# A change to a kernel

A Trainium2 kernel in Tile. Each change is traced through the code before it is run; then its result is given, and at the end why.

## The inputs

From the reference program:

~~~python
D_MODEL = 2048
BATCH = 1
SEQ = 256
DEPTH = 1
D_A = D_MODEL // 2
D_B = D_MODEL // 2
D_C = D_MODEL // 2
GROUP = 128
N_GROUPS_B = D_B // GROUP
CHUNK = 128
CONV_A = 3
CONV_C = 31
N_BRANCH = 3
D_FF = -(-8 * D_MODEL // (3 * 256)) * 256
LN_EPS = 1e-5
DEEPNORM_ALPHA = (2 * DEPTH) ** 0.25
DEEPNORM_BETA = (8 * DEPTH) ** -0.25
D_IN = 3 * D_A + 2 * D_B + 2 * D_C + N_BRANCH * D_MODEL
SPLITS = (D_A, 2 * D_A, 3 * D_A, 3 * D_A + D_B, 3 * D_A + 2 * D_B,
          3 * D_A + 2 * D_B + D_C, 3 * D_A + 2 * D_B + 2 * D_C)
kernel_name = "hybrid_gated_conv_sgu_conformer_deepnorm"
_first_inputs = setup_inputs
_narrow_inputs = setup_inputs
~~~

The reference program's inputs, by name, type and shape:

~~~text
x: float32 [1, 256, 2048]
ln_in_g: float32 [2048]
ln_in_b: float32 [2048]
w_in: float32 [1, 2048, 13312]
gate_bias: float32 [1, 6144]
conv_a_w: float32 [1, 3, 1024]
sg_ln_g: float32 [1, 1024]
sg_ln_b: float32 [1, 1024]
sg_w: float32 [1, 8, 128, 128]
sg_b: float32 [1, 8, 128]
cc_conv_w: float32 [1, 31, 1024]
cc_conv_b: float32 [1, 1024]
cc_ln_g: float32 [1, 1024]
cc_ln_b: float32 [1, 1024]
w_branch: float32 [1, 3, 1024, 2048]
w_out: float32 [1, 2048, 2048]
ln_mix_g: float32 [1, 2048]
ln_mix_b: float32 [1, 2048]
w_ffn_in: float32 [1, 2048, 11264]
w_ffn_out: float32 [1, 5632, 2048]
ln_ffn_g: float32 [1, 2048]
ln_ffn_b: float32 [1, 2048]
~~~

## The kernel

This version passes the check below. Parts that the changes do not touch are left out, as marked.

~~~python
from contextlib import ExitStack
import concourse.bass as bass
import concourse.tile as tile
from concourse import bass_utils, mybir
from concourse.masks import make_identity
from concourse._compat import with_exitstack
F32 = mybir.dt.float32
F32R = mybir.dt.float32r
BF16 = mybir.dt.bfloat16
AF = mybir.ActivationFunctionType
ALU = mybir.AluOpType
P = 128
D = 2048
S = 256
NT = S // P
DA = D // 2
KC = 31
KA = 3
DFF = 5632
EPS = 1e-5
ALPHA = 2.0 ** 0.25
NW = 512
KT = 2
RAW_BUFS = 4
SPLIT_BUFS = 7
DMA_AHEAD = 5
SPLIT_AHEAD = 3
DEFER = 2
BACKGROUND = 2
WARM = 16
SKEW = 5
POOL_SPLIT = (0,)
ACT_BLOCKS = (3, 2)
SKEW_IN = 4
SKEW_OUT = 6
# ... lines 36 to 41 stand in the diff
OFF_BU, OFF_BV = 3 * DA, 4 * DA
OFF_CA, OFF_CG = 5 * DA, 6 * DA
OFF_G = 7 * DA
@with_exitstack
def trunk_kernel(ctx: ExitStack, tc: tile.TileContext, x, ln_in_g, ln_in_b, w_in, gate_bias,
                 conv_a_w, sg_ln_g, sg_ln_b, sg_w, sg_b, cc_conv_w, cc_conv_b, cc_ln_g, cc_ln_b,
                 w_branch, w_out, ln_mix_g, ln_mix_b, w_ffn_in, w_ffn_out, ln_ffn_g, ln_ffn_b, out):
    nc = tc.nc
    PSUM = bass.MemoryType.PSUM
    const = ctx.enter_context(tc.tile_pool(name="const", bufs=1))
    wp = ctx.enter_context(tc.tile_pool(name="wp", bufs=SPLIT_BUFS))
    act = ctx.enter_context(tc.tile_pool(name="act", bufs=1))
    tmp = ctx.enter_context(tc.tile_pool(name="tmp", bufs=8))
    small = ctx.enter_context(tc.tile_pool(name="small", bufs=4))
    halves = [ctx.enter_context(tc.tile_pool(name=f"ps_half{i}", bufs=4, space=PSUM)) for i in range(2)]
    def acc_bank():
        return halves[0].tile([P, NW], F32, name="acc")
    def tp_bank():
        return blocks(halves[1].tile([P, NW], F32, name="acc"))
    x2d = x.rearrange("b s d -> (b s) d")
    out2d = out.rearrange("b s d -> (b s) d")
    def cols(j, w=NW):
        return slice(j * w, (j + 1) * w)
    def new_tmp():
        return tmp.tile([P, NW], F32, name="tmp")
    def blocks(ap):
        return ap.rearrange("p (b d) -> p b d", d=P)
    plan = []
    chunk = {}
    def add_chunk(key, src, n0, kt0, nk):
        chunk[key] = (len(plan), nk)
        for k in range(0, nk, KT):
            r0 = (kt0 + k) * P
            plan.append(src[r0:r0 + KT * P, n0:n0 + NW].rearrange("(k p) n -> p k n", p=P))
    block = {}
    fast = set()
    def add_block(key, src, n0, kt0, nk, pairs=0):
        rest = nk - 2 * pairs
        lead = min(LEAD, rest)
        steps, k = [("one", 2 * pairs + q) for q in range(lead)], 2 * pairs + lead
        for i in range(pairs):
            steps.append(("pair", i))
            upto = 2 * pairs + lead + (rest - lead) * (i + 1) // pairs
            steps.extend(("one", q) for q in range(k, upto))
            k = upto
        steps.extend(("one", q) for q in range(k, nk))
        block[key] = []
        for kind, q in steps:
            ks = (q,) if kind == "one" else (2 * q, 2 * q + 1)
            block[key].append((kind, q, len(plan)))
            if kind == "pair":
                fast.add(len(plan))
            for kk in ks:
                r0 = (kt0 + kk) * P
                plan.append(src[r0:r0 + P, n0:n0 + 2 * NW].rearrange("p (n c) -> p n c", c=NW))
    raw_t, split_t = {}, {}
    state = {"dma": 0, "split": 0}
    background = []
    def split_tile(t, n=KT):
        hi = wp.tile([P, KT, NW], F32R, name="whi")[:, 0:n, :]
        nc.scalar.copy(out=hi, in_=t)
        lo = wp.tile([P, KT, NW], F32R, name="wlo")[:, 0:n, :]
        nc.vector.tensor_tensor(out=lo, in0=t, in1=hi.bitcast(F32), op=ALU.subtract)
# ... lines 105 to 111 stand in the diff
        if ADDER:
            nc.gpsimd.dma_start(out=b12, in_=b22, accum_op=ALU.add)
        else:
            add(b12, b12, b22)
        add(ts[:, 1, :], ts[:, 0, :], b22)
        second = split_tile(t1)
        if ADDER:
            nc.scalar.copy(out=ts[:, 2, :], in_=ts[:, 1, :])
            nc.gpsimd.dma_start(out=ts[:, 2, :], in_=b21, accum_op=ALU.add)
        else:
            add(ts[:, 2, :], ts[:, 1, :], b21)
        low = split_tile(ts[:, 0:2, :])
        first = split_tile(t0)
        last = split_tile(ts[:, 2:3, :], 1)
# ... lines 126 to 137 left out
            hi = wp.tile([P, KT, NW], F32R, name="whi")
# ... lines 139 to 147 left out
        t = wp.tile([P, KT, NW], F32, name="wraw", bufs=RAW_BUFS)
# ... lines 149 to 154 left out
    def pump(i):
# ... lines 156 to 158 left out
            load_one()
        while state["split"] < min(len(plan), i + 1 + SPLIT_AHEAD) and may_split():
            split_one()
        for _ in range(min(BACKGROUND, len(background))):
            background.pop(0)()
    def mm_tile(ps, xh, xl, t, k, hi, lo, kk, first, last):
        ts = cols(t, P)
        nc.tensor.matmul(ps, lhsT=xh[:, k, ts], rhs=hi[:, kk, :], start=first, stop=False)
        nc.tensor.matmul(ps, lhsT=xh[:, k, ts], rhs=lo[:, kk, :], start=False, stop=False)
# ... lines 168 to 180 stand in the diff
        ps = [acc_bank() for _ in range(NT)]
        n = nk // KT
        for i in range(n + skew):
            if i < n:
                pump(first_tile + i)
            for t, ii in ((0, i), (1, i - skew)):
                if not 0 <= ii < n:
                    continue
                hi, lo = split_t[first_tile + ii]
                for kk in range(KT):
                    k = ii * KT + kk
                    mm_tile(ps[t], xh, xl, t, k, hi, lo, kk, k == 0, k == nk - 1)
                if ii == n - 1:
                    if t == NT - 1:
                        halves.reverse()
                    evac(t, ps[t])
            clock[0] += 1
            run_deferred()
        for i in range(n):
            split_t.pop(first_tile + i)
    def product(ps, a, b, first, last):
        (ah, al), (bh, bl) = a, b
        nc.tensor.matmul(ps, lhsT=ah, rhs=bh, start=first, stop=False)
        nc.tensor.matmul(ps, lhsT=ah, rhs=bl, start=False, stop=False)
        nc.tensor.matmul(ps, lhsT=al, rhs=bh, start=False, stop=last)
    def gemm_block(key, xs, evac, combos=None):
        steps = block[key]
# ... lines 208 to 214 stand in the diff
            return combos[0][:, c, i, :], combos[1][:, c, i, :]
        for s_, (kind, q, tile_) in enumerate(steps):
            pump(tile_)
            b = split_t.pop(tile_)
            first, last = s_ == 0, s_ == len(steps) - 1
            if kind == "one":
                hi, lo = b
                for i, ((t, n), ps) in enumerate(outs.items()):
                    product(ps, a_of(q, t), (hi[:, n, :], lo[:, n, :]), first, last)
                    if last:
                        evac(i, t, n, ps, adds.get((t, n)))
            else:
                if q == 0:
                    shared = [halves[1].tile([P, NW], F32, name="acc") for _ in range(4)]
                p1, p5, p6, p7 = shared
                st, sp = q == 0, q == pairs - 1
                product(outs[0, 1], a_of(2 * q + 1, 0), b["b21"], first, last)
                product(outs[0, 0], c_of(q, 3), b["b22"], first, last)
                product(p5, c_of(q, 0), b["t1"], st, sp)
                product(p6, c_of(q, 1), b["t2"], st, sp)
                product(p1, a_of(2 * q, 0), b["b11"], st, sp)
                product(p7, c_of(q, 2), b["t3"], st, sp)
                product(outs[1, 1], a_of(2 * q + 1, 1), b["t4"], first, last)
                if sp:
                    c1, u, r, v, w = (new_tmp() for _ in range(5))
                    nc.scalar.copy(out=c1, in_=p1)
                    nc.vector.tensor_tensor(out=u, in0=p6, in1=c1, op=ALU.add)
                    nc.vector.tensor_tensor(out=r, in0=p5, in1=u, op=ALU.subtract)
# ... lines 243 to 250 stand in the diff
        for b in range(4):
            nc.tensor.transpose(out=tp[:, b, :], in_=src[:, b, :], identity=ident)
        return tp
    def split_to(dst, b0, t, src):
        h = dst[0][:, b0:b0 + 4, cols(t, P)]
        nc.scalar.copy(out=h, in_=src)
        nc.vector.tensor_tensor(out=dst[1][:, b0:b0 + 4, cols(t, P)], in0=src, in1=h.bitcast(F32),
                                op=ALU.subtract)
    def mean_rstd(stats, mv=None, rs=None):
        if mv is None:
            mv = small.tile([P, 2], F32, name="mv")
        nc.vector.bn_aggr(out=mv, in_=stats)
        r = small.tile([P, 1], F32, name="ve")
        nc.gpsimd.tensor_scalar(out=r, in0=mv[:, 1:2], scalar1=EPS, scalar2=None, op0=ALU.add)
        if rs is None:
            rs = small.tile([P, 1], F32, name="rstd")
        nc.gpsimd.tensor_tensor(out=rs, in0=r, in1=mhalf, op=ALU.pow)
        return mv[:, 0:1], rs
    def stats_tile(name, n):
        return [small.tile([P, n, 6], F32, name=f"{name}{t}", bufs=1) for t in range(NT)]
    wi = w_in[0]
    BR_A, BR_B, BR_C = 0, 1, 2
# ... lines 273 to 282 stand in the diff
    for nm, off in (("bv", OFF_BV), ("bu", OFF_BU)):
# ... lines 284 to 295 stand in the diff
            if f + 1 == f1:
                add_chunk(("fg", f), w_ffn_in[0], f * NW, 0, 16)
                add_chunk(("fu", f), w_ffn_in[0], DFF + f * NW, 0, 16)
                continue
            if f == 0:
                add_chunk(("fg", 0), w_ffn_in[0], 0, 0, 16)
                add_chunk(("fg", 1), w_ffn_in[0], NW, 0, 16)
            else:
                add_block(("fg", f), w_ffn_in[0], f * NW, 0, 16, S_PAIRS)
            add_block(("fu", f), w_ffn_in[0], DFF + f * NW, 0, 16, S_PAIRS)
        nk = (f1 - f0) * 4
        add_block(("fo", f0, 0), w_ffn_out[0], 0, f0 * 4, nk, H_PAIRS)
        if f1 * NW < DFF:
            add_block(("fo", f0, 1), w_ffn_out[0], 2 * NW, f0 * 4, nk, H_PAIRS)
        else:
            for j in (2, 3):
                add_chunk(("fo", f0, j), w_ffn_out[0], j * NW, f0 * 4, nk)
# ... lines 313 to 319 stand in the diff
    def load_x(t):
        for c0, c1 in ((0, 2 * NW), (2 * NW, 3 * NW), (3 * NW, 4 * NW)):
            nc.sync.dma_start(out=xt[t][:, c0:c1], in_=x2d[cols(t, P), c0:c1])
    load_x(0)
    load_one()
    load_x(1)
    load_one()
    ln_rows = xpool.tile([32, P], F32, name="ln_rows")
    rows = xpool.tile([64, P], F32, name="rows")
    cwrows = xpool.tile([KC + KA, DA], F32, name="cwrows")
    sgw = xpool.tile([P, 8, P], F32, name="sgw")
# ... lines 331 to 338 left out
    mv_in = [const.tile([P, 2], F32, name=f"mvin{t}") for t in range(NT)]
    rs_in = [const.tile([P, 1], F32, name=f"rsin{t}") for t in range(NT)]
    prm = const.tile([P, 96], F32, name="prm")
    PR_ING, PR_INB, PR_MG, PR_MB, PR_SGB, PR_CB, PR_CLG, PR_CLB = 0, 16, 32, 48, 64, 72, 80, 88
# ... lines 343 to 349 left out
    tp = tp_bank()
    nc.tensor.transpose(out=tp[:, 0, 0:32], in_=ln_rows, identity=ident[0:32, 0:32])
    nc.scalar.copy(out=prm[:, 0:32], in_=tp[:, 0, 0:32])
    def norm_transposed(dst, q, t, src, mu, rs, pg, pb, out_xhat, act=2, y=None):
        nc.vector.tensor_scalar(out=out_xhat, in0=src, scalar1=mu, scalar2=rs,
                                op0=ALU.subtract, op1=ALU.mult)
        tp = transpose4(blocks(out_xhat))
        y = blocks(new_tmp()) if y is None else y
        for b in range(4):
            g, bb = pcol(pg, 4 * q + b), pcol(pb, 4 * q + b)
            if b < act:
                nc.scalar.activation(out=y[:, b, :], in_=tp[:, b, :], func=AF.Identity, scale=g, bias=bb)
            else:
                nc.vector.tensor_scalar(out=y[:, b, :], in0=tp[:, b, :], scalar1=g, scalar2=bb,
                                        op0=ALU.mult, op1=ALU.add)
# ... lines 365 to 371 stand in the diff
            nc.vector.bn_stats(out=st[:, q, :], in_=xt[t][:, cols(q)])
# ... lines 373 to 379 stand in the diff
    x_norm(0, 1)
    split_one()
    x_norm(0, 2)
    x_ms.append(x_stats(1))
    for t, q in ((1, 0), (0, 3), (1, 1), (1, 2), (1, 3)):
        x_norm(t, q)
    for r0, n, src in ((PR_MG, 16, ln_mix_g[0]), (PR_MB, 16, ln_mix_b[0]), (PR_CB, 8, cc_conv_b[0]),
                       (PR_CLG, 8, cc_ln_g[0]), (PR_CLB, 8, cc_ln_b[0])):
        nc.sync.dma_start(out=rows[r0 - 32:r0 - 32 + n, :], in_=src.rearrange("(r p) -> r p", p=P))
    nc.sync.dma_start(out=rows[PR_SGB - 32:PR_SGB - 24, :], in_=sg_b[0])
    nc.sync.dma_start(out=cwrows[0:KC, :], in_=cc_conv_w[0])
    nc.sync.dma_start(out=cwrows[KC:KC + KA, :], in_=conv_a_w[0])
    nc.sync.dma_start(out=sgw, in_=sg_w[0].rearrange("g t s -> t g s"))
# ... lines 393 to 399 stand in the diff
        nc.tensor.transpose(out=tp[:, 0, 0:64], in_=rows, identity=ident[0:64, 0:64])
        nc.vector.tensor_copy(out=prm[:, 32:96], in_=tp[:, 0, 0:64])
        for b0 in range(0, 8, 2):
            tp = tp_bank()
            for b in range(2):
                nc.tensor.transpose(out=tp[:, b, 0:KC + KA], in_=cwrows[:, cols(b0 + b, P)],
                                    identity=ident[0:KC + KA, 0:KC + KA])
# ... lines 407 to 422 stand in the diff
            sig[t] = new_tmp()
            nc.scalar.activation(out=sig[t], in_=ps, func=AF.Sigmoid)
        gemm(("cg", j), xT, evac_cg, skew=SKEW_IN if j == 0 else 0)
        def evac_ca(t, ps):
            y = new_tmp()
            nc.vector.tensor_tensor(out=y, in0=ps, in1=sig[t], op=ALU.mult)
            def later():
                if t == 0:
                    st["pad"] = brp.tile([P, 4, KC - 1 + S], F32, name="pad", bufs=2)
                    nc.vector.memset(st["pad"][:, :, 0:KC - 1], 0.0)
                tp = transpose4(blocks(y))
                nc.scalar.copy(out=st["pad"][:, :, KC - 1 + t * P:KC - 1 + (t + 1) * P], in_=tp)
                if t == NT - 1:
                    queue_conv(st["pad"])
            defer(later)
        def queue_conv(pad):
            def tap(q, b):
                if q == 0 and b == 0:
                    st["cv"] = brp.tile([P, 4, S], F32, name="cv", bufs=2)
                cv, w_ = st["cv"], cw[:, 4 * j + b, q:q + 1]
# ... lines 443 to 448 left out
            def back():
                if not cc_tok:
                    cc_tok.extend(brp.tile([P, DA], F32, name="tok", bufs=2) for _ in range(NT))
                for t in range(NT):
                    tp = transpose4(st["cv"][:, :, cols(t, P)])
                    dst = cc_tok[t][:, cols(j)]
# ... lines 455 to 463 left out
    def finish_c(y):
        for t in range(NT):
            mu, rs = mean_rstd(cc_stats[t])
            nc.vector.tensor_scalar(out=cc_tok[t], in0=cc_tok[t], scalar1=mu, scalar2=rs,
                                    op0=ALU.subtract, op1=ALU.mult)
        for b0 in range(0, 8, 2):
            tp = tp_bank().rearrange("p (b t) d -> p b (t d)", b=2)
            for b in range(2):
                for t in range(NT):
                    nc.tensor.transpose(out=tp[:, b, cols(t, P)], in_=cc_tok[t][:, cols(b0 + b, P)],
                                        identity=ident)
            z, sg = new_tmp().rearrange("p (b s) -> p b s", b=2), new_tmp().rearrange("p (b s) -> p b s", b=2)
            for b in range(2):
                nc.vector.tensor_scalar(out=z[:, b, :], in0=tp[:, b, :], scalar1=pcol(PR_CLG, b0 + b),
                                        scalar2=pcol(PR_CLB, b0 + b), op0=ALU.mult, op1=ALU.add)
            nc.scalar.activation(out=sg, in_=z, func=AF.Sigmoid)
            nc.vector.tensor_tensor(out=z, in0=z, in1=sg, op=ALU.mult)
            h = y[0][:, b0:b0 + 2, :]
            nc.scalar.copy(out=h, in_=z)
# ... lines 483 to 489 stand in the diff
            nc.scalar.copy(out=vt[t, j], in_=ps)
            nc.vector.bn_stats(out=bst[t][:, j, :], in_=vt[t, j])
        gemm(("bv", j), xT, evac_bv)
    def norm_v(t, j, mu, rs):
        v = vt[t, j]
        return [lambda: nc.vector.scalar_tensor_tensor(out=v, in0=v, scalar=mu, in1=b_ln[0][:, cols(j)],
                                                       op0=ALU.subtract, op1=ALU.mult),
                lambda: nc.vector.scalar_tensor_tensor(out=v, in0=v, scalar=rs, in1=b_ln[1][:, cols(j)],
                                                       op0=ALU.mult, op1=ALU.add)]
    b_ms = [mean_rstd(bst[t]) for t in range(NT)]
    background[:0] = [f for j in range(2) for t in range(NT) for f in norm_v(t, j, *b_ms[t])]
    yb = new_y()
    for j in range(2):
        def evac_bu(t, ps, j=j):
            u = new_tmp()
            nc.scalar.copy(out=u, in_=ps)
# ... lines 506 to 512 stand in the diff
                                                   scalar=pcol(PR_SGB, 4 * j + b), in1=u[:, cols(b, P)],
                                                   op0=ALU.add, op1=ALU.mult)
                defer(lambda: split_to(yb, 4 * j, t, transpose4(blocks(u))), 3)
# ... lines 516 to 603 stand in the diff
        cwx.close()
        ffp = ctx.enter_context(tc.tile_pool(name="ffp", bufs=1))
# ... lines 606 to 660 stand in the diff
            cs = R[t][:, cols(j)]
            nc.vector.scalar_tensor_tensor(out=cs, in0=cs, scalar=ALPHA, in1=gj, op0=ALU.mult, op1=ALU.mult)
# ... lines 663 to 674 stand in the diff
        nc.scalar.activation(out=a, in_=c, func=AF.Sigmoid)
        nc.vector.tensor_tensor(out=a, in0=c, in1=a, op=ALU.mult)
# ... lines 677 to 694 stand in the diff
        if not last_part:
            return
        nc.vector.bn_stats(out=stf[t][:, j, :], in_=r_)
        if j < 3:
            return
        mu, rs = mean_rstd(stf[t])
        for q in range(4):
            r_ = R[t][:, cols(q)]
            nc.vector.scalar_tensor_tensor(out=r_, in0=r_, scalar=mu, in1=f_ln[0, q],
                                           op0=ALU.subtract, op1=ALU.mult)
            nc.vector.scalar_tensor_tensor(out=r_, in0=r_, scalar=rs, in1=f_ln[1, q],
# ... lines 706 to 712 stand in the diff
            if f == 0 or f + 1 == f1:
                for n in range(min(2, f1 - f)):
                    def evac_fg(t, ps, n=n):
                        gate[t, n] = silu(ps)
                    gemm(("fg", f + n), x2T, evac_fg, skew=SKEW if f + n == 0 else 0)
            else:
                def evac_fgb(i, t, n, ps, add):
                    gate[t, n] = silu(ps, add)
# ... lines 721 to 736 stand in the diff
                for i, src in enumerate((ln_ffn_g, ln_ffn_b)):
                    for q in range(4):
                        f_ln[i, q] = bcast(src, q)
                for j in (2, 3):
                    gemm(("fo", f0, j), hT, lambda t, ps, j=j: add_out(t, j, ps), skew=SKEW_OUT if j == 3 else 0)
            else:
                gemm_block(("fo", f0, b), hT, lambda i, t, n, ps, add, b=b: add_out(t, 2 * b + n, total(ps, add)), hS)
_INS = ["x", "ln_in_g", "ln_in_b", "w_in", "gate_bias", "conv_a_w", "sg_ln_g", "sg_ln_b", "sg_w", "sg_b",
        "cc_conv_w", "cc_conv_b", "cc_ln_g", "cc_ln_b", "w_branch", "w_out", "ln_mix_g", "ln_mix_b",
        "w_ffn_in", "w_ffn_out", "ln_ffn_g", "ln_ffn_b"]
_OUTS = [((1, 256, 2048), "float32")]
def kernel(**inputs):
# ... lines 749 to 755 left out
    for name in _INS:
        a = _np.ascontiguousarray(inputs[name])
        arrays[f"in_{name}_dram"] = a
        args.append(nc.dram_tensor(f"in_{name}_dram", a.shape, _mybir.dt.from_np(a.dtype), kind="ExternalInput").ap())
    for i, (shape, dtype) in enumerate(_OUTS):
        dt = _mybir.dt.from_np(_np.dtype(dtype))
        args.append(nc.dram_tensor(f"out_{i}_dram", shape, dt, kind="ExternalOutput").ap())
# ... lines 763 to 767 left out
~~~

## The check

Each version is built for the chip and then run in the instruction-level simulator with its race detector on. The run must end, and the outputs must be finite and agree with the reference within bounds. A version can fail by a data race, a semaphore race, a deadlock, NaN or inf, wrong values, a read of memory that it has not written, or a refusal by the build. The simulator fills memory that was never written with NaN and refuses most reads of bytes that still belong to an earlier tile. Tile gives a tile its slot at its first write; tiles of one tag take their slots in the order in which the code first writes them, while other ready work may be reordered; a deadlock over slots is found when the kernel is built.

## Change 1, to the kernel above

~~~diff
--- before.py
+++ after.py
@@ -36,6 +36,8 @@
 FF_PARTS = ((0, 4), (4, 8), (8, 11))
 S_PAIRS = 3
 H_PAIRS = 2
+SUMS_AT = 5
+X_PAIRS = 2
 LEAD = 6
 ADDER = False
 OFF_AB, OFF_AC, OFF_AH = 0, DA, 2 * DA
@@ -105,7 +107,7 @@
         return hi, lo
     def split_pair(t0, t1):
         b12, b11, b22, b21 = t0[:, 0, :], t0[:, 1, :], t1[:, 0, :], t1[:, 1, :]
-        ts = ffp.tile([P, 3, NW], F32, name="tsum", bufs=1)
+        ts = wp.tile([P, 3, NW], F32, name="tsum", bufs=1)
         def add(out, a, b):
             nc.vector.tensor_tensor(out=out, in0=a, in1=b, op=ALU.add)
         add(ts[:, 0, :], b11, b12)
@@ -168,13 +170,13 @@
         nc.tensor.matmul(ps, lhsT=xl[:, k, ts], rhs=hi[:, kk, :], start=False, stop=last)
     deferred = []
     clock = [0]
-    def defer(fn, after=DEFER):
-        deferred.append((clock[0] + after, fn))
-    def run_deferred():
-        due = [f for at, f in deferred if at <= clock[0]]
-        deferred[:] = [d for d in deferred if d[0] > clock[0]]
-        for f in due:
-            f()
+    def defer(fn, after=DEFER, banks=True):
+        deferred.append((clock[0] + after, fn, banks))
+    def run_deferred(held=False):
+        due = [d for d in deferred if d[0] <= clock[0] and not (held and d[2])]
+        deferred[:] = [d for d in deferred if d not in due]
+        for d in due:
+            d[1]()
     def gemm(key, xs, evac, skew=0):
         first_tile, nk = chunk[key]
         xh, xl = xs
@@ -208,7 +210,7 @@
         xh, xl = xs
         pairs = sum(kind == "pair" for kind, _, _ in steps)
         outs = {at: acc_bank() for at in ((0, 1), (1, 1), (0, 0), (1, 0))}
-        adds, shared = {}, None
+        adds, shared, free_at = {}, None, 0
         def a_of(k, t):
             return xh[:, k, cols(t, P)], xl[:, k, cols(t, P)]
         def c_of(i, c):
@@ -243,8 +245,9 @@
                     nc.vector.tensor_tensor(out=v, in0=u, in1=p7, op=ALU.subtract)
                     nc.vector.tensor_tensor(out=w, in0=p7, in1=r, op=ALU.add)
                     adds = {(0, 1): c1, (1, 1): v, (0, 0): r, (1, 0): w}
+                    free_at = s_ + 3
             clock[0] += 1 if kind == "one" else 2
-            run_deferred()
+            run_deferred(shared is not None and not 0 < free_at <= s_ and not last)
         halves.reverse()
     def transpose4(src):
         tp = tp_bank()
@@ -273,10 +276,9 @@
     def plan_in(nm, off, j):
         add_chunk((nm, j), wi, off + j * NW, 0, 16)
     def plan_branch(n):
-        for j in range(4):
-            add_chunk(("g", n, j), wi, OFF_G + n * D + j * NW, 0, 16)
-        for j in range(4):
-            add_chunk(("p", n, j), w_branch[0, n], j * NW, 0, 8)
+        for b in range(2):
+            add_block(("g", n, b), wi, OFF_G + n * D + 2 * b * NW, 0, 16, X_PAIRS)
+            add_block(("p", n, b), w_branch[0, n], 2 * b * NW, 0, 8)
     for j in range(2):
         plan_in("cg", OFF_CG, j)
         plan_in("ca", OFF_CA, j)
@@ -284,12 +286,12 @@
         for j in range(2):
             plan_in(nm, off, j)
     plan_branch(BR_B)
-    for j in range(2):
-        for nm, off in (("ac", OFF_AC), ("ah", OFF_AH), ("ab", OFF_AB)):
-            plan_in(nm, off, j)
+    for nm, off in (("ac", OFF_AC), ("ah", OFF_AH), ("ab", OFF_AB)):
+        add_block(nm, wi, off, 0, 16, X_PAIRS)
     plan_branch(BR_A)
     plan_branch(BR_C)
-    for j in range(4):
+    add_block(("o", 0), w_out[0], 0, 0, 16, X_PAIRS)
+    for j in (2, 3):
         add_chunk(("o", j), w_out[0], j * NW, 0, 16)
     for f0, f1 in FF_PARTS:
         for f in range(f0, f1, 2):
@@ -313,7 +315,6 @@
     cwx = ExitStack()
     cwp = cwx.enter_context(tc.tile_pool(name="cwp", bufs=1))
     cw = cwp.tile([P, 8, KC + KA], F32, name="cw")
-    wT = cwp.tile([P, 8, P], F32, name="wT")
     xin = ExitStack()
     xpool = xin.enter_context(tc.tile_pool(name="xpool", bufs=1))
     xt = [xpool.tile([P, D], F32, name=f"x{t}") for t in range(NT)]
@@ -365,7 +366,22 @@
         split_to(dst, 4 * q, t, y)
     def new_xt(pool):
         return (pool.tile([P, 16, S], F32R, name="th"), pool.tile([P, 16, S], F32R, name="tl"))
+    def token_sums(dst, q, y0, y1, n):
+        a11, a12, a21, a22 = y0[:, 0:2 * n:2, :], y0[:, 1:2 * n:2, :], y1[:, 0:2 * n:2, :], y1[:, 1:2 * n:2, :]
+        xa, xb = (new_tmp().rearrange("p (c b d) -> p c b d", c=2, d=P)[:, :, 0:n, :] for _ in range(2))
+        x1, x2, x3, x4 = xa[:, 0], xa[:, 1], xb[:, 0], xb[:, 1]
+        for o, p_, q_, op in ((x1, a21, a22, ALU.subtract), (x2, x1, a11, ALU.subtract),
+                              (x3, a21, a11, ALU.subtract), (x4, a12, x2, ALU.add)):
+            nc.vector.tensor_tensor(out=o, in0=p_, in1=q_, op=op)
+        for c, o in ((0, xa), (2, xb)):
+            h = dst[0][:, c:c + 2, q:q + n, :]
+            nc.scalar.copy(out=h, in_=o)
+            nc.vector.tensor_tensor(out=dst[1][:, c:c + 2, q:q + n, :], in0=o, in1=h.bitcast(F32), op=ALU.subtract)
     xT = new_xt(act)
+    def new_sums():
+        return tuple(act.tile([P, 4, H_PAIRS, P], F32R, name=f"sum{i}") for i in range(2))
+    xTS = new_sums()
+    x_kept = [blocks(xpool.tile([P, NW], F32, name=f"xk{t}")) for t in range(NT)]
     def x_stats(t):
         st = small.tile([P, 4, 6], F32, name="st", bufs=2)
         for q in range(4):
@@ -373,7 +389,8 @@
         return mean_rstd(st, mv_in[t], rs_in[t])
     def x_norm(t, q):
         mu, rs = x_ms[t]
-        norm_transposed(xT, q, t, xt[t][:, cols(q)], mu, rs, PR_ING, PR_INB, new_tmp(), act=ACT_BLOCKS[t])
+        norm_transposed(xT, q, t, xt[t][:, cols(q)], mu, rs, PR_ING, PR_INB, new_tmp(), act=ACT_BLOCKS[t],
+                        y=x_kept[t] if q == 0 else None)
     x_ms = [x_stats(0)]
     split_one()
     x_norm(0, 0)
@@ -393,7 +410,7 @@
     br = ExitStack()
     brp = None
     cc_tok, cc_stats = [], stats_tile("cst", 2)
-    b_ln = []
+    b_ln, wT = [], []
     def more_params():
         nonlocal brp
         tp = tp_bank()
@@ -407,16 +424,18 @@
             nc.vector.tensor_copy(out=cw[:, b0:b0 + 2, :], in_=tp[:, 0:2, 0:KC + KA])
         nc.gpsimd.affine_select(out=sgw, in_=sgw, pattern=[[0, 8], [-1, P]], base=0, channel_multiplier=1,
                                 compare_op=ALU.is_ge, fill=0.0)
-        for b0 in range(0, 8, 4):
-            tp = transpose4(sgw[:, b0:b0 + 4, :])
-            nc.scalar.copy(out=wT[:, b0:b0 + 4, :], in_=tp)
+        tps = [transpose4(sgw[:, b0:b0 + 4, :]) for b0 in range(0, 8, 4)]
         xin.close()
         brp = br.enter_context(tc.tile_pool(name="brp", bufs=1))
+        wT.append(blocks(brp.tile([P, D], F32, name="merged0")[:, 0:DA]))
+        for i, tp in enumerate(tps):
+            nc.scalar.copy(out=wT[0][:, 4 * i:4 * i + 4, :], in_=tp)
         for src in (sg_ln_g, sg_ln_b):
             t_ = brp.tile([P, DA], F32, name="tok", bufs=2)
             nc.scalar.dma_start(out=t_, in_=src[0:1].broadcast_to([P, DA]))
             b_ln.append(t_)
-    defer(more_params)
+    defer(lambda: token_sums(xTS, 0, x_kept[0], x_kept[1], X_PAIRS), SUMS_AT, False)
+    defer(more_params, SUMS_AT + 1)
     def branch_c_chunk(j):
         sig, st = {}, {}
         def evac_cg(t, ps):
@@ -483,7 +502,7 @@
             nc.vector.tensor_tensor(out=y[1][:, b0:b0 + 2, :], in0=z, in1=h.bitcast(F32), op=ALU.subtract)
     def new_y():
         return (brp.tile([P, 8, S], F32R, name="yh"), brp.tile([P, 8, S], F32R, name="yl"))
-    vt = {(t, j): brp.tile([P, NW], F32, name="gate", bufs=8) for t in range(NT) for j in range(2)}
+    vt = {(t, j): brp.tile([P, NW], F32, name="gate", bufs=4) for t in range(NT) for j in range(2)}
     bst = stats_tile("bst", 2)
     for j in range(2):
         def evac_bv(t, ps, j=j):
@@ -506,7 +525,7 @@
             def later():
                 mx = tp_bank()
                 for b in range(4):
-                    nc.tensor.matmul(mx[:, b, :], lhsT=wT[:, 4 * j + b, :], rhs=vt[t, j][:, cols(b, P)],
+                    nc.tensor.matmul(mx[:, b, :], lhsT=wT[0][:, 4 * j + b, :], rhs=vt[t, j][:, cols(b, P)],
                                      start=True, stop=True)
                 for b in range(4):
                     nc.vector.scalar_tensor_tensor(out=u[:, cols(b, P)], in0=mx[:, b, :],
@@ -516,88 +535,119 @@
             defer(later, 3 + t)
         gemm(("bu", j), xT, evac_bu)
     merged = [brp.tile([P, D], F32, name=f"merged{t}") for t in range(NT)]
-    def branch(n, y, first, prepare=None, mT=None):
-        gates = {}
-        for j in range(4):
-            gb = brp.tile([P, NW], F32, name="gb", bufs=2)
-            o = n * D + j * NW
-            nc.scalar.dma_start(out=gb, in_=gate_bias[0:1, o:o + NW].broadcast_to([P, NW]))
-            def evac_g(t, ps, j=j, gb=gb):
-                g = brp.tile([P, NW], F32, name="gate", bufs=8)
-                nc.vector.tensor_tensor(out=g, in0=ps, in1=gb, op=ALU.add)
+    def total(ps, add):
+        if add is None:
+            return ps
+        c = new_tmp()
+        nc.vector.tensor_tensor(out=c, in0=ps, in1=add, op=ALU.add)
+        return c
+    def to_left(dst, sums, k, t, a, after):
+        def go():
+            tp = transpose4(blocks(a))
+            if k > 0:
+                split_to(dst, 4 * k, t, tp)
+                return
+            y = kept[t] = blocks(new_tmp())
+            nc.scalar.copy(out=y, in_=tp)
+            split_to(dst, 0, t, y)
+            if t == NT - 1:
+                defer(lambda: token_sums(sums, 0, kept[0], kept[1], H_PAIRS), 1, False)
+        defer(go, after)
+    kept = {}
+    def branch(n, y, first, mT=None):
+        for b in range(2):
+            gates = {}
+            gb = [brp.tile([P, NW], F32, name="gb", bufs=2) for _ in range(2)]
+            for i in range(2):
+                o = n * D + (2 * b + i) * NW
+                nc.scalar.dma_start(out=gb[i], in_=gate_bias[0:1, o:o + NW].broadcast_to([P, NW]))
+            def evac_g(i, t, h, ps, add):
+                g = gates[t, h] = brp.tile([P, NW], F32, name="gate", bufs=4)
+                nc.vector.tensor_tensor(out=g, in0=total(ps, add), in1=gb[h], op=ALU.add)
                 nc.scalar.activation(out=g, in_=g, func=AF.Sigmoid)
-                gates[j, t] = g
-            gemm(("g", n, j), xT, evac_g)
-            if j == 1 and prepare is not None:
-                defer(prepare)
-        if mT is not None:
-            mT.extend(new_xt(act))
-        for j in range(4):
-            def evac_p(t, ps, j=j):
+            gemm_block(("g", n, b), xT, evac_g, xTS)
+            if b == 1 and mT is not None:
+                mT.extend(new_xt(act))
+                mTS.extend(new_sums())
+                later = late[:]
+                late.clear()
+                for i, f in enumerate(later):
+                    f(DEFER + i)
+            def evac_p(i, t, h, ps, add):
+                j = 2 * b + h
                 m = merged[t][:, cols(j)]
+                z = gates[t, h]
                 if first:
-                    nc.vector.tensor_tensor(out=m, in0=ps, in1=gates[j, t], op=ALU.mult)
+                    nc.vector.tensor_tensor(out=m, in0=ps, in1=z, op=ALU.mult)
                 else:
-                    z = gates[j, t]
                     nc.vector.tensor_tensor(out=z, in0=ps, in1=z, op=ALU.mult)
                     nc.vector.tensor_tensor(out=m, in0=m, in1=z, op=ALU.add)
                 if mT is not None:
-                    defer(lambda: split_to(mT, 4 * j, t, transpose4(blocks(m))), 2)
-            gemm(("p", n, j), y, evac_p)
-    branch(BR_B, yb, True)
+                    def move(after):
+                        to_left(mT, mTS, j, t, m, after)
+                    if b == 0:
+                        late.append(move)
+                    else:
+                        move(DEFER + i)
+            gemm_block(("p", n, b), y(), evac_p)
+    late, mTS = [], []
+    branch(BR_B, lambda: yb, True)
     ya = new_y()
-    def branch_a_chunk(j):
-        ac, st = {}, {}
-        def evac_ac(t, ps):
-            ac[t] = new_tmp()
-            nc.scalar.copy(out=ac[t], in_=ps)
-        gemm(("ac", j), xT, evac_ac)
-        def evac_ah(t, ps):
-            u = ac[t]
-            nc.vector.tensor_tensor(out=u, in0=ps, in1=u, op=ALU.mult)
-            def later():
-                if t == 0:
-                    st["pad"] = brp.tile([P, 4, KC - 1 + S], F32, name="pad", bufs=2)
-                    nc.vector.memset(st["pad"][:, :, 0:KA - 1], 0.0)
-                tp = transpose4(blocks(u))
-                pad = st["pad"]
-                nc.scalar.copy(out=pad[:, :, KA - 1 + t * P:KA - 1 + (t + 1) * P], in_=tp)
-                if t < NT - 1:
-                    return
-                cv = st["cv"] = brp.tile([P, 4, S], F32, name="cv", bufs=2)
-                for q in range(KA):
-                    for b in range(4):
-                        w_ = cw[:, 4 * j + b, KC + q:KC + q + 1]
-                        if q == 0:
-                            nc.vector.tensor_scalar(out=cv[:, b, :], in0=pad[:, b, 0:S], scalar1=w_,
-                                                    scalar2=None, op0=ALU.mult)
-                        else:
-                            nc.vector.scalar_tensor_tensor(out=cv[:, b, :], in0=pad[:, b, q:q + S], scalar=w_,
-                                                           in1=cv[:, b, :], op0=ALU.mult, op1=ALU.add)
-            defer(later)
-        gemm(("ah", j), xT, evac_ah)
-        def evac_ab(t, ps):
+    ac, pads, cvs = {}, {}, {}
+    def evac_ac(i, t, h, ps, add):
+        a = ac[t, h] = brp.tile([P, NW], F32, name="gate", bufs=4)
+        if add is None:
+            nc.scalar.copy(out=a, in_=ps)
+        else:
+            nc.vector.tensor_tensor(out=a, in0=ps, in1=add, op=ALU.add)
+    gemm_block("ac", xT, evac_ac, xTS)
+    def evac_ah(i, t, h, ps, add):
+        u = ac[t, h]
+        nc.vector.tensor_tensor(out=u, in0=total(ps, add), in1=u, op=ALU.mult)
+        def later():
+            if h not in pads:
+                pads[h] = brp.tile([P, 4, KC - 1 + S], F32, name="pad", bufs=2)
+                nc.vector.memset(pads[h][:, :, 0:KA - 1], 0.0)
+            pad = pads[h]
+            tp = transpose4(blocks(u))
+            nc.scalar.copy(out=pad[:, :, KA - 1 + t * P:KA - 1 + (t + 1) * P], in_=tp)
+            if t < NT - 1:
+                return
+            cv = cvs[h] = brp.tile([P, 4, S], F32, name="cv", bufs=2)
+            for q in range(KA):
+                for b in range(4):
+                    w_ = cw[:, 4 * h + b, KC + q:KC + q + 1]
+                    if q == 0:
+                        nc.vector.tensor_scalar(out=cv[:, b, :], in0=pad[:, b, 0:S], scalar1=w_,
+                                                scalar2=None, op0=ALU.mult)
+                    else:
+                        nc.vector.scalar_tensor_tensor(out=cv[:, b, :], in0=pad[:, b, q:q + S], scalar=w_,
+                                                       in1=cv[:, b, :], op0=ALU.mult, op1=ALU.add)
+        defer(later, DEFER + i)
+    gemm_block("ah", xT, evac_ah, xTS)
+    def evac_ab(i, t, h, ps, add):
+        a = total(ps, add)
+        if add is None:
             a = new_tmp()
             nc.scalar.copy(out=a, in_=ps)
-            def later():
-                tp = transpose4(blocks(a))
-                z = blocks(a)
-                nc.vector.tensor_tensor(out=z, in0=tp, in1=st["cv"][:, :, cols(t, P)], op=ALU.mult)
-                split_to(ya, 4 * j, t, z)
-            defer(later)
-        gemm(("ab", j), xT, evac_ab)
-    for j in range(2):
-        branch_a_chunk(j)
-    branch(BR_A, ya, False)
+        def later():
+            tp = transpose4(blocks(a))
+            z = blocks(a)
+            nc.vector.tensor_tensor(out=z, in0=tp, in1=cvs[h][:, :, cols(t, P)], op=ALU.mult)
+            split_to(ya, 4 * h, t, z)
+        defer(later, DEFER + i)
+    gemm_block("ab", xT, evac_ab, xTS)
+    branch(BR_A, lambda: ya, False)
     while background:
         background.pop(0)()
     yc, mT = [], []
     def prepare_c():
         yc.extend(new_y())
         finish_c(yc)
-    branch(BR_C, yc, False, prepare_c, mT)
+    defer(prepare_c, 3)
+    branch(BR_C, lambda: yc, False, mT)
     ffp = None
-    R, x2T, xS, hS, kept = [], [], [], [], {}
+    R, x2T, xS = [], [], []
     def open_ffn():
         nonlocal ffp
         br.close()
@@ -606,55 +656,45 @@
         x2T.extend(new_xt(ffp))
         R.extend(ffp.tile([P, D], F32, name=f"R{t}") for t in range(NT))
         xS.extend(ffp.tile([P, 4, S_PAIRS, P], F32R, name=f"xS{i}") for i in range(2))
-        hS.extend(ffp.tile([P, 4, H_PAIRS, P], F32R, name=f"hS{i}") for i in range(2))
-    defer(open_ffn)
+    defer(open_ffn, 1)
     def bcast(src, j):
         t_ = new_tmp()
         nc.scalar.dma_start(out=t_, in_=src[0:1, cols(j)].broadcast_to([P, NW]))
         return t_
     stm = stats_tile("stm", 4)
     lg2, lb2 = (a.rearrange("(o d) -> o d", o=1) for a in (ln_in_g, ln_in_b))
+    res = {}
+    def residual(j):
+        gj, bj = bcast(lg2, j), bcast(lb2, j)
+        for t in range(NT):
+            xr = res[t, j] = R[t][:, cols(j)]
+            nc.sync.dma_start(out=xr, in_=x2d[cols(t, P), cols(j)])
+            nc.vector.scalar_tensor_tensor(out=xr, in0=xr, scalar=mv_in[t][:, 0:1], in1=gj,
+                                           op0=ALU.subtract, op1=ALU.mult)
+            nc.vector.scalar_tensor_tensor(out=xr, in0=xr, scalar=rs_in[t], in1=bj,
+                                           op0=ALU.mult, op1=ALU.add)
+    def evac_o(t, j, ps, add=None):
+        dst = R[t][:, cols(j)]
+        nc.vector.scalar_tensor_tensor(out=dst, in0=dst, scalar=ALPHA, in1=total(ps, add),
+                                       op0=ALU.mult, op1=ALU.add)
+        nc.vector.bn_stats(out=stm[t][:, j, :], in_=dst)
+        if j < 3:
+            return
+        mu, rs = mean_rstd(stm[t])
+        for q in range(4):
+            r_ = R[t][:, cols(q)]
+            y = None
+            if 2 * q < S_PAIRS:
+                y = kept[t, q] = blocks(ffp.tile([P, NW], F32, name="a", bufs=4))
+            norm_transposed(x2T, q, t, r_, mu, rs, PR_MG, PR_MB, r_, y=y)
+        if t == NT - 1:
+            for q in range((S_PAIRS + 1) // 2):
+                defer(lambda q=q: token_sums(xS, 2 * q, kept[0, q], kept[1, q], min(2, S_PAIRS - 2 * q)), 6 + q, False)
     for j in range(4):
-        res = {}
-        def residual(j=j, res=res):
-            gj, bj = bcast(lg2, j), bcast(lb2, j)
-            for t in range(NT):
-                xr = new_tmp()
-                nc.sync.dma_start(out=xr, in_=x2d[cols(t, P), cols(j)])
-                nc.vector.scalar_tensor_tensor(out=xr, in0=xr, scalar=mv_in[t][:, 0:1], in1=gj,
-                                               op0=ALU.subtract, op1=ALU.mult)
-                nc.vector.scalar_tensor_tensor(out=xr, in0=xr, scalar=rs_in[t], in1=bj,
-                                               op0=ALU.mult, op1=ALU.add)
-                res[t] = xr
-        def evac_o(t, ps, j=j, res=res):
-            dst = R[t][:, cols(j)]
-            nc.vector.scalar_tensor_tensor(out=dst, in0=res[t], scalar=ALPHA, in1=ps,
-                                           op0=ALU.mult, op1=ALU.add)
-            nc.vector.bn_stats(out=stm[t][:, j, :], in_=dst)
-            if j == 3:
-                mu, rs = mean_rstd(stm[t])
-                for q in range(4):
-                    r_ = R[t][:, cols(q)]
-                    y = None
-                    if 2 * q < S_PAIRS:
-                        y = kept[t, q] = blocks(ffp.tile([P, NW], F32, name="a", bufs=4))
-                    norm_transposed(x2T, q, t, r_, mu, rs, PR_MG, PR_MB, r_, y=y)
-                if t == NT - 1:
-                    for q in range((S_PAIRS + 1) // 2):
-                        defer(lambda q=q: token_sums(xS, 2 * q, kept[0, q], kept[1, q], min(2, S_PAIRS - 2 * q)), 6 + q)
-        defer(residual)
-        gemm(("o", j), mT, evac_o, skew=SKEW if j == 3 else 0)
-    def token_sums(dst, q, y0, y1, n):
-        a11, a12, a21, a22 = y0[:, 0:2 * n:2, :], y0[:, 1:2 * n:2, :], y1[:, 0:2 * n:2, :], y1[:, 1:2 * n:2, :]
-        xa, xb = (new_tmp().rearrange("p (c b d) -> p c b d", c=2, d=P)[:, :, 0:n, :] for _ in range(2))
-        x1, x2, x3, x4 = xa[:, 0], xa[:, 1], xb[:, 0], xb[:, 1]
-        for o, p_, q_, op in ((x1, a21, a22, ALU.subtract), (x2, x1, a11, ALU.subtract),
-                              (x3, a21, a11, ALU.subtract), (x4, a12, x2, ALU.add)):
-            nc.vector.tensor_tensor(out=o, in0=p_, in1=q_, op=op)
-        for c, o in ((0, xa), (2, xb)):
-            h = dst[0][:, c:c + 2, q:q + n, :]
-            nc.scalar.copy(out=h, in_=o)
-            nc.vector.tensor_tensor(out=dst[1][:, c:c + 2, q:q + n, :], in0=o, in1=h.bitcast(F32), op=ALU.subtract)
+        defer(lambda j=j: residual(j), 7 + 2 * j, False)
+    gemm_block(("o", 0), mT, lambda i, t, h, ps, add: evac_o(t, h, ps, add), mTS)
+    for j in (2, 3):
+        gemm(("o", j), mT, lambda t, ps, j=j: evac_o(t, j, ps), skew=SKEW if j == 3 else 0)
     def mix_residual(j):
         gj, bj = bcast(ln_mix_g, j), bcast(ln_mix_b, j)
         for t in range(NT):
@@ -663,12 +703,6 @@
             nc.vector.scalar_tensor_tensor(out=cs, in0=bj, scalar=ALPHA, in1=cs, op0=ALU.mult, op1=ALU.add)
     stf = stats_tile("stf", 4)
     f_ln = {}
-    def total(ps, add):
-        if add is None:
-            return ps
-        c = new_tmp()
-        nc.vector.tensor_tensor(out=c, in0=ps, in1=add, op=ALU.add)
-        return c
     def silu(ps, add=None):
         c = total(ps, add)
         a = ffp.tile([P, NW], F32, name="a", bufs=4)
@@ -677,18 +711,6 @@
         return a
     def gated(a, ps, add=None):
         nc.vector.tensor_tensor(out=a, in0=total(ps, add), in1=a, op=ALU.mult)
-    def to_hT(hT, k, t, a, after):
-        def go():
-            tp = transpose4(blocks(a))
-            if k > 0:
-                split_to(hT, 4 * k, t, tp)
-                return
-            y = kept[t] = blocks(new_tmp())
-            nc.scalar.copy(out=y, in_=tp)
-            split_to(hT, 0, t, y)
-            if t == NT - 1:
-                defer(lambda: token_sums(hS, 0, kept[0], kept[1], H_PAIRS), 1)
-        defer(go, after)
     def add_out(t, j, ps):
         r_ = R[t][:, cols(j)]
         nc.vector.tensor_tensor(out=r_, in0=r_, in1=ps, op=ALU.add)
@@ -706,7 +728,7 @@
                                            op0=ALU.mult, op1=ALU.add)
             (nc.sync, nc.scalar)[q % 2].dma_start(out=out2d[cols(t, P), cols(q)], in_=r_)
     for f0, f1 in FF_PARTS:
-        hT = new_xt(act)
+        hT, hS = new_xt(act), new_sums()
         last_part = f1 * NW == DFF
         for f in range(f0, f1, 2):
             gate = {}
@@ -721,16 +743,16 @@
                 gemm_block(("fg", f), x2T, evac_fgb, xS)
             if f < 4:
                 for j in range(f, f + 2):
-                    defer(lambda j=j: mix_residual(j), 2 + 2 * (j - f))
+                    defer(lambda j=j: mix_residual(j), 2 + 2 * (j - f), False)
             if f + 1 == f1:
                 def evac_fu(t, ps):
                     gated(gate[t, 0], ps)
-                    to_hT(hT, f - f0, t, gate[t, 0], DEFER + t)
+                    to_left(hT, hS, f - f0, t, gate[t, 0], DEFER + t)
                 gemm(("fu", f), x2T, evac_fu)
             else:
                 def evac_fub(i, t, n, ps, add):
                     gated(gate[t, n], ps, add)
-                    to_hT(hT, f + n - f0, t, gate[t, n], DEFER + i)
+                    to_left(hT, hS, f + n - f0, t, gate[t, n], DEFER + i)
                 gemm_block(("fu", f), x2T, evac_fub, xS)
         for b in range(2):
             if b == 1 and last_part:
~~~

### Trace

1. Hunks in order.
 - Constants `SUMS_AT`, `X_PAIRS`. Tag `tsum` moves from `ffp` to `wp`.
 - `defer`/`run_deferred` gain a bank flag. `gemm_block` holds bank users until `free_at`.
 - `plan_branch`, `ac/ah/ab` and `("o",0)` become blocks.
 - `wT` leaves `cwp` for tag `merged0`. `token_sums` moves up; `sum0/sum1` are in `act`; `x_kept` is in `xpool`.
 - `more_params` runs at 6, the sums at 5. Tag `gate` goes from 8 slots to 4.
 - `branch`, branch A and `to_left` are rewritten. `open_ffn` is deferred by 1, `residual` by 7+2j and now into `R`. `hS` comes from `act`.

2. Does space hold? The branch phase, in bytes:
 - wp 57344+16384+6144 = 79872; act 32768+8192 = 40960; tmp 16384.
 - Visible const, small and cw come to about 3360.
 - brp: gate 8192, tok 8192, pad 9152, cv 8192, merged 16384, y 16384, gb 4096 = 70592.
 - The total is about 211168, against the about 208 KiB usable in the Trainium skill's SBUF page.
 The FFN phase replaces brp with x2T 32768, R 16384, xS 12288 and a 8192, and is smaller. Both fit.

3. Block shape for nk=16, pairs=2. `rest`=12 and `lead`=6, giving ones 4..9, pair 0, ones 10..12, pair 1, ones 13..15: 14 steps, 16 clocks. For nk=8, pairs=0 there are eight ones. `free_at`=10+3=13 is the last step. Four `outs` and four `shared` banks fill all eight. Bank users are held from s=6 to s=12 by `shared is not None and not 0 < free_at <= s_ and not last`. Background `back()` goes through `pump` only to `defer`, so it is held like the other bank users. The shared products and combining reads depend on nothing in `back()`, so no cycle forms.

4. Are xTS and x_kept safe? `token_sums` is due at clock 5 and `more_params`, which closes `xin`, at 6. All `x_norm` calls come before. The transposes of `sgw` are also traced before `xin.close()`; only PSUM is read afterwards. Closed.

5. Does `wT` on `merged0` collide with `merged[0]`? The last bu evacuation at clock c puts `later` at c+3 and c+4, in steps 1 and 2 of branch B's first block. The first write to `merged[0]` is in `evac_p`, a whole gate block later. The follow-up `split_to(yb...)` falls at c+6 and c+7, before the hold at s=6. Closed by those clocks.

6. Tag `gate` with 4 slots: `vt` has 2×2 tiles, last read by the matmuls of step 5. Each half of a branch makes four gates at the last step of g, consumed by `evac_p` before the next four. `ac` makes four; their last reads are the ah transposes, before branch A's first gate evacuation. No fifth live tile appears.

7. Tags `pad` and `cv` in branch A: `pads[1]` comes first, then `pads[0]`, which needs the second conv pad or `pads[1]` freed. Pumps before that point number about 122 from the first tap, so some 244 background pops, while 8+2·124 tap entries may be queued. The last taps are then traced after the memset that may wait for their slot. Those taps need only pad, cw and cv, so they are ready work and may overtake. `cvs[0]` waits for `back()` of chunk 1, which waits for its taps and a bank, or for the last readers of `cvs[1]`. No cycle in the printed lines; the queueing lines are left out.

8. mT and mTS: allocated after `gemm_block(("g", n, 1)...)` in branch C, the last reader of xT and xTS. The `late` moves, four of them, go at +2..+5 inside p's eight steps, and the sums one clock later. For b=1, with c the clock at p's last step, moves are due at c+2 (t0,j3), c+3 (t1,j3), c+4 (t0,j2), c+5 (t1,j2). Block `("o",0)` starts with q=4..7 at s0..s3 and reaches q=8 at s4, traced after clock c+5. Column block 8 is written by then, just in time.

9. Those moves read `merged`, a `brp` tile. When does `brp` close? After p's last step the clock is c+1, so `defer(open_ffn, 1)` is due at c+2, and that function begins with `br.close()`. At clock c+2, after s0 of `("o",0)`, the list gives move 0 and then `open_ffn`. Moves 1, 2 and 3 come at c+3, c+4 and c+5, after the close, and each calls `transpose4(blocks(a))` with `a` a slice of `merged`.

10. Was that so before? The old `split_to(mT...)` was due at c+2 and the old `defer(open_ffn)` at c+3, so every read came before the close. The new staggering by `i` with the shorter delay inverts three of the four reads. `residual`, the first writer of `ffp`'s `R`, is due at c+8, so in code order the three reads still precede overwriting. But `br` no longer owns those bytes: `ffp` is opened over them, and R's DMA into them depends on nothing but slot freedom. If release of `merged` covers only accesses traced before the close, the DMA may pass the transposes. If every accessor counts, the order holds. The printed code does not decide this.

11. Remaining places. `residual` into R: j=0 at c+8, j=3 at c+14, all before block o's final evacuation at c+16; `banks=False` lets them through the hold. `hS` from `act`, per part: its first write follows the previous part's last `fo` read. `evac_o` reads stm complete at j=3, since 0 and 1 come from the block and 2 from the chunk. PSUM operands: `scalar_tensor_tensor` has one PSUM input at most, and `total` likewise. All are fine.

12. Weighing: the sums, gates and slots close. What remains is step 9, fixed by clock arithmetic on every schedule: three transposes of `merged` after its pool is closed and its range handed to `ffp`. The forecast is that the version fails on this read of a given-up tile, with some chance that release waits for the late readers and it passes.

Verdict before the run: it reads memory that it has not written, or goes out of bounds (chance of passing: 36 in 100).

### Result

The version passed the check. It also gave the right result on a Trainium2 chip.

## Why change 1 passed

A near version deadlocked:

~~~text
DeadlockException: Deadlock detected!
Tile gb_5637 (needed by I-5639, InstDMACopy from kernel.py::562) is waiting for a slot of tag 'gb' (without tag= or offset=, a tile's tag is its name) of pool 'brp' (bufs=2); all of that tag's slots are held by gb_5063, gb_5064.
Tile acc_5239 (needed by I-5240, InstMatmult from kernel.py::491) is waiting for a slot of tag 'acc' (without tag= or offset=, a tile's tag is its name) of pool 'ps_half0' (bufs=4); all of that tag's slots are held by acc_5198, acc_5199, acc_5200, acc_5201.
[cut]
~~~

From that version to this one (the hunks that bear on the fault; 4 others are left out):

~~~diff
--- before.py
+++ after.py
@@ -171,11 +171,11 @@
     deferred = []
     clock = [0]
-    def defer(fn, after=DEFER):
-        deferred.append((clock[0] + after, fn))
-    def run_deferred():
-        due = [f for at, f in deferred if at <= clock[0]]
-        deferred[:] = [d for d in deferred if d[0] > clock[0]]
-        for f in due:
-            f()
+    def defer(fn, after=DEFER, banks=True):
+        deferred.append((clock[0] + after, fn, banks))
+    def run_deferred(held=False):
+        due = [d for d in deferred if d[0] <= clock[0] and not (held and d[2])]
+        deferred[:] = [d for d in deferred if d not in due]
+        for d in due:
+            d[1]()
     def gemm(key, xs, evac, skew=0):
         first_tile, nk = chunk[key]
@@ -211,5 +211,5 @@
         pairs = sum(kind == "pair" for kind, _, _ in steps)
         outs = {at: acc_bank() for at in ((0, 1), (1, 1), (0, 0), (1, 0))}
-        adds, shared = {}, None
+        adds, shared, free_at = {}, None, 0
         def a_of(k, t):
             return xh[:, k, cols(t, P)], xl[:, k, cols(t, P)]
@@ -246,6 +246,7 @@
                     nc.vector.tensor_tensor(out=w, in0=p7, in1=r, op=ALU.add)
                     adds = {(0, 1): c1, (1, 1): v, (0, 0): r, (1, 0): w}
+                    free_at = s_ + 3
             clock[0] += 1 if kind == "one" else 2
-            run_deferred()
+            run_deferred(shared is not None and not 0 < free_at <= s_ and not last)
         halves.reverse()
     def transpose4(src):
@@ -644,5 +645,5 @@
         yc.extend(new_y())
         finish_c(yc)
-    defer(prepare_c, 8)
+    defer(prepare_c, 3)
     branch(BR_C, lambda: yc, False, mT)
     ffp = None
~~~

The easiest place to break is the window of `gemm_block` between its first and last pair. There `outs` holds one PSUM half and `shared` the other, until the last pair's combining reads free `shared`.

The near version ran `defer(prepare_c, 8)`. Six lead steps and one pair add 8 clocks, so `finish_c` was traced just after pair 0. Its four `tp_bank()` calls wait for `shared`, and its eight `new_tmp()` tiles (`z`, `sg`, four rounds) wait for those transposes. The combining that frees `shared` needs five more `tmp` tiles (`c1,u,r,v,w`). Tiles of one tag are first written in code order, so these queue behind `z` and `sg`. The cycle closes.

In the message, `acc_5239` is wanted by a matmul instruction whose line falls, by count, on `finish_c`'s transpose; its holders are likely the four `shared` banks. `gb_5637` is likely downstream: the gates that read the held pair never finish. The rule comes from the given slot-order rule and the code; the message is cut.

Here `defer(prepare_c, 3)` is traced after the third lead step, before `shared` exists. The `held` test keeps other bank-using deferred work out from the first pair until three steps after the last one, or until the block's last step where that comes sooner.

The trace in hindsight. Steps 10 and 12 went wrong. The clock arithmetic of step 9 is right: `br.close()` comes at c+2 and three `transpose4(blocks(a))` reads of `merged` at c+3 to c+5. What was assumed is that closing the pool could end the tile before accesses traced later. Tile makes a tile's release depend on all its accessors, and `residual`, the first writer of `R`, is deferred by 7. The pass agrees with that; how the build enforces it was not run apart.

Step 3 looked at the right window but counted banks only and tested `back()`. It never followed `tmp` order from the combining step to bank users. No step visited `defer(prepare_c, 3)`. Counting 6+2=8 clocks against `new_tmp()` in `finish_c` and `c1, u, r, v, w = (new_tmp() for _ in range(5))` would have shown why 3 is safe.

To carry over. When deferred work can be traced while a block holds every PSUM bank, check whether it takes a bank and then a tile of a tag that the bank-freeing step also needs. Judge a tile's lifetime at a pool close by all its accessors, not by where the close stands.
